# Rescheduling the MLP: a sixth seven-product up-projection block, and down-projections of the last two blocks split into two K halves

A Trainium2 kernel in Tile, reviewed for correctness before it was run.

## The reference

~~~python
import jax, jax.numpy as jnp
from jax import lax
import numpy as np
D_MODEL = 2048
BATCH = 1
SEQ = 256
DEPTH = 2
N_MIXERS = 2
HEAD_DIM = 128
EPS = 1e-6
FOX_HEADS = D_MODEL // HEAD_DIM
FOX_BLOCK = 128
DIL_PATTERNS = ((128, 1), (512, 4), (2048, 16))
N_GROUPS = len(DIL_PATTERNS)
DIL_SPAN = 128
DIL_HEADS = D_MODEL // (2 * HEAD_DIM)
DIL_V_DIM = D_MODEL // DIL_HEADS
ALIBI_MAX_EXP = 8.0
D_FF = 4 * D_MODEL
N_FOX_LAYERS = (DEPTH + 1) // 2
N_DIL_LAYERS = DEPTH // 2
kernel_name = "fox_dilated_hybrid_trunk"
def rms_norm(x, g):
    xf = x.astype(jnp.float32)
    y = xf * lax.rsqrt(jnp.mean(xf * xf, axis=-1, keepdims=True) + EPS)
    return (y * g.astype(jnp.float32)).astype(x.dtype)
def sq_relu_mlp(h, w_up, w_down):
    a = jax.nn.relu(h @ w_up)
    return (a * a) @ w_down
def fox_attention(h, w_in, b_f, q_gain, k_gain, w_out):
    B, S, _ = h.shape
    H, dh = FOX_HEADS, HEAD_DIM
    proj = h @ w_in
    q, k, v, f = jnp.split(proj, [H * dh, 2 * H * dh, 3 * H * dh], axis=-1)
    q = rms_norm(q.reshape(B, S, H, dh), q_gain)
    k = rms_norm(k.reshape(B, S, H, dh), k_gain)
    v = v.reshape(B, S, H, dh)
    log_f = jax.nn.log_sigmoid((f + b_f).astype(jnp.float32))
    c = jnp.cumsum(log_f, axis=1)
    c_keys = jnp.transpose(c, (0, 2, 1))
    nb = S // FOX_BLOCK
    qb = jnp.moveaxis(q.reshape(B, nb, FOX_BLOCK, H, dh), 1, 0)
    cb = jnp.moveaxis(c.reshape(B, nb, FOX_BLOCK, H), 1, 0)
    kpos = jnp.arange(S)
    scale = dh ** -0.5
    def one_block(args):
        i, q_i, c_i = args
        s = jnp.einsum('bqhd,bkhd->bhqk', q_i, k, preferred_element_type=jnp.float32) * scale
        s = s + jnp.transpose(c_i, (0, 2, 1))[..., None] - c_keys[:, :, None, :]
        qpos = i * FOX_BLOCK + jnp.arange(FOX_BLOCK)
        causal = kpos[None, :] <= qpos[:, None]
        s = jnp.where(causal, s, -jnp.inf)
        p = jax.nn.softmax(s, axis=-1)
        return jnp.einsum('bhqk,bkhd->bqhd', p.astype(v.dtype), v)
    o = lax.map(one_block, (jnp.arange(nb), qb, cb))
    o = jnp.moveaxis(o, 0, 1).reshape(B, S, H * dh)
    return o @ w_out
def dilated_group(q, k, v, slopes, r):
    B, S, H, dh = q.shape
    L = S // r
    nb = -(-L // DIL_SPAN)
    Lp = nb * DIL_SPAN
    def to_blocks(t):
        t = t.reshape((B, L, r) + t.shape[2:])
        t = jnp.moveaxis(t, 2, 1)
        t = jnp.pad(t, [(0, 0), (0, 0), (0, Lp - L)] + [(0, 0)] * (t.ndim - 3))
        return t.reshape((B, r, nb, DIL_SPAN) + t.shape[3:])
    def with_prev(t):
        prev = jnp.pad(t, [(0, 0), (0, 0), (1, 0)] + [(0, 0)] * (t.ndim - 3))[:, :, :-1]
        return jnp.concatenate([prev, t], axis=3)
    def from_blocks(t):
        t = t.reshape((B, r, Lp) + t.shape[4:])[:, :, :L]
        t = jnp.moveaxis(t, 1, 2)
        return t.reshape((B, S) + t.shape[3:])
    qb = to_blocks(q)
    kw = with_prev(to_blocks(k))
    vw = with_prev(to_blocks(v))
    s = jnp.einsum('brnqhd,brnkhd->brnhqk', qb, kw, preferred_element_type=jnp.float32) * dh ** -0.5
    qi = jnp.arange(DIL_SPAN)[:, None]
    kj = jnp.arange(2 * DIL_SPAN)[None, :]
    delta = qi + DIL_SPAN - kj
    blk = jnp.arange(nb)[:, None, None]
    valid = (delta >= 0) & (delta <= DIL_SPAN) & ((blk > 0) | (kj >= DIL_SPAN))
    alibi = -slopes.astype(jnp.float32)[:, None, None] * (delta * r).astype(jnp.float32)
    s = jnp.where(valid[None, None, :, None], s + alibi, -jnp.inf)
    m = jnp.max(s, axis=-1)
    p = jnp.exp(s - m[..., None])
    den = jnp.sum(p, axis=-1)
    num = jnp.einsum('brnhqk,brnkhd->brnqhd', p, vw.astype(jnp.float32))
    return (from_blocks(jnp.swapaxes(m, 3, 4)),
            from_blocks(jnp.swapaxes(den, 3, 4)),
            from_blocks(num))
def dilated_attention(h, w_in, q_gain, k_gain, w_out):
    B, S, _ = h.shape
    G, H, dh, dv = N_GROUPS, DIL_HEADS, HEAD_DIM, DIL_V_DIM
    proj = h @ w_in
    q, k, v = jnp.split(proj, [G * H * dh, 2 * G * H * dh], axis=-1)
    q = rms_norm(q.reshape(B, S, G, H, dh), q_gain[:, None, :])
    k = rms_norm(k.reshape(B, S, G, H, dh), k_gain[:, None, :])
    v = v.reshape(B, S, H, dv)
    slopes = jnp.exp2(-ALIBI_MAX_EXP * jnp.arange(1, G * H + 1, dtype=jnp.float32) / (G * H)).reshape(G, H)
    ms, dens, nums = [], [], []
    for g, (window, r) in enumerate(DIL_PATTERNS):
        m_g, den_g, num_g = dilated_group(q[:, :, g], k[:, :, g], v, slopes[g], r)
        ms.append(m_g); dens.append(den_g); nums.append(num_g)
    m_all = jnp.stack(ms, 0)
    w = jnp.exp(m_all - jnp.max(m_all, axis=0, keepdims=True))
    den = jnp.sum(w * jnp.stack(dens, 0), axis=0)
    num = jnp.sum(w[..., None] * jnp.stack(nums, 0), axis=0)
    o = (num / den[..., None]).reshape(B, S, H * dv).astype(h.dtype)
    return o @ w_out
def setup_inputs(seed: int = 0) -> dict:
    key = jax.random.key(seed)
    ks = jax.random.split(key, 16)
    D = D_MODEL
    nrm = lambda k, shape, fan_in: jax.random.normal(k, shape, jnp.float32) * fan_in ** -0.5
    x = jax.random.normal(ks[0], (BATCH, SEQ, D), jnp.float32)
    fox_qkv = nrm(ks[1], (N_FOX_LAYERS, D, 3 * FOX_HEADS * HEAD_DIM), D)
    fox_fg = 0.1 * nrm(ks[2], (N_FOX_LAYERS, D, FOX_HEADS), D)
    fox_w_in = jnp.concatenate([fox_qkv, fox_fg], axis=-1)
    fox_b_f = 3.0 + 0.1 * jax.random.normal(ks[3], (N_FOX_LAYERS, FOX_HEADS), jnp.float32)
    fox_q_gain = 1.0 + 0.02 * jax.random.normal(ks[4], (N_FOX_LAYERS, HEAD_DIM), jnp.float32)
    fox_k_gain = 1.0 + 0.02 * jax.random.normal(ks[5], (N_FOX_LAYERS, HEAD_DIM), jnp.float32)
    fox_w_out = nrm(ks[6], (N_FOX_LAYERS, FOX_HEADS * HEAD_DIM, D), FOX_HEADS * HEAD_DIM)
    dil_cols = 2 * N_GROUPS * DIL_HEADS * HEAD_DIM + DIL_HEADS * DIL_V_DIM
    dil_w_in = nrm(ks[7], (N_DIL_LAYERS, D, dil_cols), D)
    dil_q_gain = 1.0 + 0.02 * jax.random.normal(ks[8], (N_DIL_LAYERS, N_GROUPS, HEAD_DIM), jnp.float32)
    dil_k_gain = 1.0 + 0.02 * jax.random.normal(ks[9], (N_DIL_LAYERS, N_GROUPS, HEAD_DIM), jnp.float32)
    dil_w_out = nrm(ks[10], (N_DIL_LAYERS, DIL_HEADS * DIL_V_DIM, D), DIL_HEADS * DIL_V_DIM)
    mix_norm_g = 1.0 + 0.02 * jax.random.normal(ks[11], (DEPTH, D), jnp.float32)
    mlp_norm_g = 1.0 + 0.02 * jax.random.normal(ks[12], (DEPTH, D), jnp.float32)
    mlp_w_up = nrm(ks[13], (DEPTH, D, D_FF), D)
    mlp_w_down = nrm(ks[14], (DEPTH, D_FF, D), D_FF)
    return {"x": x, "fox_w_in": fox_w_in, "fox_b_f": fox_b_f, "fox_q_gain": fox_q_gain,
            "fox_k_gain": fox_k_gain, "fox_w_out": fox_w_out, "dil_w_in": dil_w_in,
            "dil_q_gain": dil_q_gain, "dil_k_gain": dil_k_gain, "dil_w_out": dil_w_out,
            "mix_norm_g": mix_norm_g, "mlp_norm_g": mlp_norm_g,
            "mlp_w_up": mlp_w_up, "mlp_w_down": mlp_w_down}
def reference(x, fox_w_in, fox_b_f, fox_q_gain, fox_k_gain, fox_w_out, dil_w_in,
              dil_q_gain, dil_k_gain, dil_w_out, mix_norm_g, mlp_norm_g, mlp_w_up, mlp_w_down):
    for i in range(DEPTH):
        j = i // N_MIXERS
        h = rms_norm(x, mix_norm_g[i])
        if i % N_MIXERS == 0:
            mix = fox_attention(h, fox_w_in[j], fox_b_f[j], fox_q_gain[j], fox_k_gain[j], fox_w_out[j])
        else:
            mix = dilated_attention(h, dil_w_in[j], dil_q_gain[j], dil_k_gain[j], dil_w_out[j])
        x = x + mix.astype(x.dtype)
        h = rms_norm(x, mlp_norm_g[i])
        x = x + sq_relu_mlp(h, mlp_w_up[i], mlp_w_down[i]).astype(x.dtype)
    return x
_drawn_inputs = setup_inputs
def setup_inputs(seed=0):
    import zlib
    import numpy as np
    out = dict(_drawn_inputs(seed))
    spreads = {}
    factors = {'fox_b_f': 23.272,
     'fox_q_gain': 8.0,
     'fox_k_gain': 8.0,
     'dil_q_gain': 8.0,
     'dil_k_gain': 8.0,
     'mix_norm_g': 4.687}
    for name, (base, spread) in spreads.items():
        noise = np.random.default_rng([zlib.crc32(name.encode()), seed]).standard_normal(out[name].shape)
        drawn = base * np.exp(spread * noise) if base else spread * noise
        out[name] = __import__('jax').numpy.asarray(drawn.astype(out[name].dtype))
    for name, factor in factors.items():
        out[name] = (out[name] * factor).astype(out[name].dtype)
    return out
~~~

## The kernel before

This version passed the check below.

Parts that the change does not touch are left out, as marked.

~~~python
import math
from contextlib import ExitStack
import concourse.bass as bass
import concourse.tile as tile
from concourse import mybir
from concourse.masks import make_identity
from concourse._compat import with_exitstack
F32 = mybir.dt.float32
F32R = mybir.dt.float32r
I32 = mybir.dt.int32
AF = mybir.ActivationFunctionType
ALU = mybir.AluOpType
AX = mybir.AxisListType
PSUM = bass.MemoryType.PSUM
P = 128
D = 2048
S = 256
NT = S // P
NC = 512
NX = D // NC
KC = D // P
DFF = 4 * D
FH = 16
DH = 8
EPS = 1e-6
BIG = 1e30
SCALE = 128.0 ** -0.5
DILATION = (1, 4, 16)
SPAN = 128
N_SLOPES = 3 * DH
RAW_BUFS = 5
W_BUFS = 5
W_SUB = 2
RAW_SUB = 2
PARTS = ((0, 12), (12, 16))
OUT_PARTS = ((0, 12), (12, 14), (14, 16))
S_BUFS = 5
LAST_DOWN_PARTS = ((0, 8), (8, 12), (12, 16))
HC = NC // 2
PRODUCTS = (((0, 1, 5), (1, 0, 0)), ((2, 0, 1), (3, 1, 3)), ((4, 0, 2), (5, 1, 6)))
SUM_TAGS = ("kh3", "kl3", "kh4", "kl4", "kh5", "kl5", "q0", "q1", "q2", "qkw0", "qkw1", "qkw2", "pT", "t1")
WIDE = ((1, 0), (2, 0), (2, 2), (3, 0), (3, 2))
WIDE_AT = ((15, 19, 23, 27, 31, 34, 37, 39, 41, 42, 42, 43), (45, 47, 50, 53, 55, 58, 61, 63, 66, 67, 67, 68),
           (71, 74, 77, 79, 82, 85, 87, 90, 93, 93, 94, 95), (98, 101, 103, 106, 109, 111, 114, 117, 119, 119, 120, 120),
           (122, 125, 127, 130, 133, 135, 138, 141, 143, 143, 144, 145))
UP_ALONE = ((2, 3), (2, 3), (), ())
def wide_slots():
    for (b, n), at in zip(WIDE, WIDE_AT):
        for pr in range(KC // 2):
            yield at[pr], (b, n, 0, pr)
            yield at[pr], (b, n, 1, pr)
            yield at[pr] + (2 if at[pr] == WIDE_AT[0][0] else 1), (b, n, 2, pr)
        for pr in range(0, KC // 2, 2):
            yield at[KC // 2 + pr // 2], (b, n, 3, pr)
class Jobs:
    def __init__(self):
        self.now = 0
        self.live = []
        self.done = set()
        self.running = False
        self.each_step = None
    def spawn(self, gen):
        self.live.append([self.now, None, gen])
        if not self.running:
            self._run()
    def _run(self):
        self.running = True
        for job in list(self.live):
            while job[0] <= self.now and (job[1] is None or job[1] in self.done):
                try:
                    got = next(job[2])
                except StopIteration:
                    self.live.remove(job)
                    break
                if isinstance(got, int):
                    job[0], job[1] = self.now + got, None
                    if not got:
                        continue
                else:
                    job[1] = got
        self.running = False
    def tick(self):
        self.now += 1
# ... lines 84 to 88 left out
    def need(self, key):
        tries = 0
        while key not in self.done:
            self.tick()
            tries += 1
            assert tries < 10000, key
@with_exitstack
def trunk(ctx: ExitStack, tc, x, fox_w_in, fox_b_f, fox_q_gain, fox_k_gain, fox_w_out, dil_w_in,
# ... lines 97 to 100 left out
    shift = [0]
    def clear(steps):
        return steps + (jobs.now + steps + 1 + shift[0]) % 2
    def pin():
        traced = nc.cur_bb.bb.instructions
        at = len(traced)
        while at and traced[at - 1] is not pinned["last"]:
            at -= 1
        for i in traced[at:]:
            before = pinned.get(i.engine)
            if before is not None:
                tc.add_manual_dep(
# ... lines 113 to 115 left out
            pinned[i.engine] = i
        pinned["last"] = traced[-1]
    const = ctx.enter_context(tc.tile_pool(name="const", bufs=1))
    act = ctx.enter_context(tc.tile_pool(name="act", bufs=1))
    wpool = ctx.enter_context(tc.tile_pool(name="wpool", bufs=1))
    work = ctx.enter_context(tc.tile_pool(name="work", bufs=1))
    small = ctx.enter_context(tc.tile_pool(name="small", bufs=8))
    dram = ctx.enter_context(tc.tile_pool(name="dram", bufs=1, space=bass.MemoryType.DRAM))
    ps_acc = ctx.enter_context(tc.tile_pool(name="ps_acc", bufs=2, space=PSUM))
    ps_tp = ctx.enter_context(tc.tile_pool(name="ps_tp", bufs=2, space=PSUM))
    ps_sc = ctx.enter_context(tc.tile_pool(name="ps_sc", bufs=2, space=PSUM))
    warm = small.tile([P, 1], F32, tag="warm", name="warm", bufs=1)
    pinned["last"] = nc.gpsimd.memset(warm, 0.0).ins
    jobs.each_step = pin
    ident = const.tile([P, P], F32, name="ident")
    make_identity(nc, ident)
    mhalf = const.tile([P, 8], F32, name="mhalf")
    nc.gpsimd.memset(mhalf, -0.5)
    spare = ps_acc.tile([P, NC], F32, tag="acc0", name="spare")
    zeros = work.tile([P, P], F32R, tag="w", name="zeros", bufs=6)
# ... lines 136 to 140 left out
    gain = const.tile([P, 4 * KC + 8], F32, name="gain")
    MLP_G, FOX_G, DIL_G = 2 * KC + 8, 2 * KC, 2 * KC + 2
    def gain_rows(name, sources):
        rows = work.tile([2 * KC + 8, P], F32, tag="s", name=name, bufs=S_BUFS)
# ... lines 145 to 149 left out
    def gain_columns(name, rows, at):
        n = rows.shape[0]
        ps = ps_tp.tile([P, 512], F32, tag="tp", name=f"ps_{name}")
# ... lines 153 to 155 left out
    xt = [act.tile([P, NT, NC], F32, tag=f"x{n}", name=f"x{n}") for n in range(NX)]
    xv = x[0].rearrange("(t p) d -> p t d", p=P)
    bf = const.tile([P, FH], F32, name="bf")
    wfs = work.tile([P, KC, 2 * FH], F32R, tag="t1", name="wfs")
    tables = {}
    def distances():
        di = work.tile([P, 3 * P], I32, tag="s", name="di", bufs=S_BUFS)
# ... lines 163 to 165 left out
    def more_constants():
        yield 5
        wf = work.tile([P, KC, FH], F32, tag="t2", name="wf")
# ... lines 169 to 182 left out
        mask = work.tile([P, 3 * P], F32, tag="t0", name="mask")
# ... lines 184 to 188 left out
    def dilation_tables():
# ... lines 190 to 192 left out
        df = work.tile([P, 3 * P], F32, tag="s", name="df", bufs=S_BUFS)
        nc.vector.tensor_copy(df, di)
        for g, r in enumerate(DILATION):
            t = work.tile([P, 3 * P], F32, tag=f"t{g}", name=f"dist{g}")
            ok = work.tile([P, 3 * P], F32, tag="s", name=f"ok{g}", bufs=S_BUFS)
# ... lines 198 to 201 left out
            if r > 1:
                ri = work.tile([P, 3 * P], I32, tag="s", name=f"ri{g}", bufs=S_BUFS)
# ... lines 204 to 224 left out
    def add(w, rows, cols):
        for r in range(rows[0], rows[1], RAW_SUB * P):
            units.append((len(plan), "rows"))
            plan.append(pair_of(w, r, cols))
            for slot in woven["due"].get(woven["count"], ()):
                add_slot(*slot)
            woven["count"] += 1
    def add_slot(w, c, what, pr):
        r = pr * RAW_SUB * P
        if what == 3:
            units.append((len(plan), "rows"))
            plan.append([((slice(0, RAW_SUB), slice(0, NC)),
                          w[r:r + 2 * RAW_SUB * P, c:c + NC].rearrange("(c q p) n -> p c q n", p=P, q=RAW_SUB)[:, :, 0])])
            return
        if what == 0:
            woven["at"] = len(plan)
            for first, by in ((0, NC), (NC, -NC)):
                corner = w[r:r + P, c + first:c + first + NC]
                rows, columns = corner.ap
                crosswise = bass.AP(corner.tensor, corner.offset, [rows, [rows[0] * P + by, RAW_SUB], columns])
                plan.append([((slice(0, RAW_SUB), slice(0, NC)), crosswise)])
        units.append((woven["at"] + 1, ("crossed", "differences", "sums")[what]))
    def add_group(*chunks, parts=PARTS):
        for a, b in parts:
            for w, cols in chunks:
                add(w, (a * P, b * P), cols)
    def add_out(w):
        add_group(*((w, [(n * NC, NC)]) for n in range(3)), parts=OUT_PARTS)
        for n in range(3, NX):
            add(w, (0, D), [(n * NC, NC)])
# ... lines 255 to 258 left out
    def add_mlp(l):
# ... lines 260 to 262 left out
        for b in range(4):
            if b == 0:
                add_group(*((mlp_w_up[l], [(n * NC, NC)]) for n in range(2)))
            for n in UP_ALONE[b]:
                add(mlp_w_up[l], (0, D), [(b * D + n * NC, NC)])
            down = mlp_w_down[l][b * D:(b + 1) * D]
            together = 3 if b == 3 else 0
            add_group(*((down, [(n * NC, NC)]) for n in range(together)), parts=LAST_DOWN_PARTS)
            for n in range(together, NX):
                add(down, (0, D), [(n * NC, NC)])
        woven["due"] = {}
    add_mlp(0)
    for q4 in range(4):
# ... lines 276 to 289 left out
    state = {"raw": 0, "split": 0, "done": 0}
    raws, splits = [], []
    def load():
        i = state["raw"]
        if i >= len(plan):
            return
        t = wpool.tile([P, RAW_SUB, NC], F32, tag="raw", name=f"raw{i}", bufs=RAW_BUFS)
        for (k, columns), src in plan[i]:
            hold(t)
            for rows in [slice(x, x + 1) for x in range(RAW_SUB)] if i == 1 else [None]:
                nc.sync.dma_start(t[:, k if rows is None else rows, columns], src if rows is None else src[:, rows])
        raws.append(t)
        state["raw"] += 1
    def split(parts=(slice(0, W_SUB),)):
        i = state["split"]
        if i >= len(units):
            return
        hi = wpool.tile([P, W_SUB, NC], F32R, tag="wh", name=f"wh{i}", bufs=W_BUFS)
        lo = wpool.tile([P, W_SUB, NC], F32R, tag="wl", name=f"wl{i}", bufs=W_BUFS)
        splits.append((hi, lo))
        state["split"] += 1
        for part in parts:
            split_part(i, part)
        if parts:
            next_load()
    def split_part(i, part):
        n, of = units[i]
        raw, (hi, lo) = raws[n], splits[i]
        if of == "crossed":
            quarters[:] = [work.tile([P, RAW_SUB, NC], F32, tag=x, name=f"{x}_{n}", bufs=1) for x in ("sd", "v")]
# ... lines 320 to 328 left out
    def next_load():
        n, of = units[state["split"] - 1]
        spent.update({"rows": (n,), "crossed": (n - 1, n)}.get(of, ()))
        while state["done"] in spent:
            state["done"] += 1
        while state["raw"] < min(len(plan), state["done"] + RAW_BUFS):
            load()
    def in_turn(w, apart=NC // 2):
# ... lines 337 to 339 left out
    def halves(t, apart=NC // 2):
        return t.rearrange("p (b h n) -> p b h n", n=apart, h=2)
    used = [0]
    turn = {"next": 0, "only": None}
    def sums(pool=ps_acc, tag=None):
        if tag is None:
            tag = f"acc{turn['next'] if turn['only'] is None else turn['only']}"
            turn["next"] = 1 - turn["next"]
        return [pool.tile([P, NC], F32, tag=tag, name=f"acc{used[0]}_{t}") for t in range(NT)]
    def product_steps(acc, keys, lhs, steps, post=None):
        for k in steps:
            jobs.need(keys(k))
            i = k % W_SUB
            hi, lo = (in_turn(w[:, i, :]) for w in splits[used[0]])
            ah, al = lhs(k)
            for t in range(NT):
                tok = slice(t * P, (t + 1) * P)
                first, last = k == 0, k == KC - 1
                nc.tensor.matmul(acc[t], ah[:, tok], hi, start=first, stop=False)
                nc.tensor.matmul(acc[t], ah[:, tok], lo, start=False, stop=False)
                nc.tensor.matmul(acc[t], al[:, tok], hi, start=False, stop=last)
            if post is not None and k == KC - 1:
                jobs.spawn(post(acc))
            if i == W_SUB - 1:
                used[0] += 1
                if "opening" not in issued:
                    split()
            jobs.tick()
            if i == W_SUB - 1 and woven["do"]:
                for slot in woven["due"].get(woven["count"], ()):
                    woven["do"](*slot)
                woven["count"] += 1
    def product(keys, lhs, post):
        acc = sums()
        at_once = turn["only"] is not None
        product_steps(acc, keys, lhs, range(KC), post if at_once else None)
        if not at_once:
            jobs.spawn(post(acc))
    def in_group(new, steps, posts, parts=PARTS):
        banks = []
        for a, b in parts:
            for n, post in enumerate(posts):
                if a == 0:
                    banks.append(new(n))
                steps(banks[n], range(a, b))
                if b == KC:
                    jobs.spawn(post(banks[n]))
    def last_product(keys, lhs, ready):
        parts = [(0, slice(0, NC)), (1, slice(0, S)), (1, slice(S, NC))]
        acc = sums() + [ps_tp.tile([P, NC], F32, tag="tp", name="last")]
        begin = used[0]
        steps = [(k, x) for k in range(KC // 2) for x in range(len(parts))]
        steps += [(k, x) for x in range(len(parts)) for k in range(KC // 2, KC)]
        for k, x in steps:
            jobs.need(keys(k))
            t, cols = parts[x]
            hi, lo = (in_turn(w[:, k % W_SUB, :])[:, 0, cols.start // 2:cols.stop // 2, :]
                      for w in splits[begin + k // W_SUB])
            ah, al = lhs(k)
            tok = slice(t * P, (t + 1) * P)
            first, last = k == 0, k == KC - 1
            to = acc[x][:, 0:cols.stop - cols.start]
            nc.tensor.matmul(to, ah[:, tok], hi, start=first, stop=False)
            nc.tensor.matmul(to, ah[:, tok], lo, start=False, stop=False)
            nc.tensor.matmul(to, al[:, tok], hi, start=False, stop=last)
            if last:
                ready(to, t, cols)
            if k < KC // 2 and x == len(parts) - 1:
                if k % W_SUB == W_SUB - 1:
                    split()
                jobs.tick()
    hT = {}
    rstd = {}
    def norm_begin(tag):
        rstd[tag] = small.tile([P, NT], F32, tag="rstd", name=f"rstd_{tag}", bufs=2)
        hT[tag] = [None] * (KC // 2)
        return small.tile([P, NT, NX], F32, tag="ssp", name=f"ssp_{tag}", bufs=2)
    def transposed_by_dma(tag, col, n):
        tiles = []
        for t in range(NT):
            if tag != "n2" and n == 2:
                if t == 0:
                    both = work.tile([P, 3, 3 * P], F32, tag="sd", name=f"turned_{tag}_{n}", bufs=1)
                tile_ = both.rearrange("p a b -> p (a b)")[:, t * NC:(t + 1) * NC]
            else:
                tile_ = work.tile([P, NC], F32, tag="w", name=f"turned_{tag}_{n}_{t}", bufs=6)
            blocks = dram.tile([4, 32, 4, P], F32, tag="blocks", name=f"blocks_{tag}_{n}_{t}", bufs=4)
# ... lines 427 to 436 left out
        for half in range(2):
            pr = n * 2 + half
            both = act.tile([P, 2, 2, S], F32R, tag="hT", name=f"hT_{tag}_{pr}", bufs=KC // 2)
            if tag != "n2":
                if n == NX - 1:
                    yield ("sums", tag, half)
                room = rooms[tag, pr] = room_for(f"{tag}_{pr}", pr)
                for i in range(2):
                    gc = gain[:, col + pr * 2 + i:col + pr * 2 + i + 1]
                    for t in range(NT):
                        src = tiles[t][0].rearrange("p (i b r) -> p b i r", i=4, b=4)[:, half * 2 + i]
                        nc.scalar.activation(room[i][:, t, :].rearrange("p (i r) -> p i r", i=4), src, AF.Copy, scale=gc)
                of = [(both[:, i, 1, :], room[i].rearrange("p t n -> p (t n)"), both[:, i, 0, :]) for i in range(2)]
                for _, whole, hi in of:
# ... lines 451 to 457 left out
            for i in range(2):
                gc = gain[:, col + pr * 2 + i:col + pr * 2 + i + 1]
                for t in range(NT):
                    src = tiles[t][0].rearrange("p (i b r) -> p b i r", i=4, b=4)[:, half * 2 + i]
                    hi, lo = (both[:, i, x, t * P:(t + 1) * P].rearrange("p (i r) -> p i r", i=4) for x in range(2))
                    nc.scalar.activation(hi, src, AF.Copy, scale=gc)
                    nc.vector.scalar_tensor_tensor(lo, src, gc, hi.bitcast(F32), ALU.mult, ALU.subtract)
            hT[tag][pr] = both
# ... lines 466 to 468 left out
    def room_for(name, pr):
        if pr == 4 or pr == 5:
            both = work.tile([P, 2, 2, P], F32, tag="vw" if pr == 4 else "t1", name=f"room_{name}", bufs=1)
            return both[:, 0], both[:, 1]
        tags = {2: ("bias", "bias"), 3: ("t0", "t2")}.get(pr, ("s", "s"))
        return [work.tile([P, 2, P], F32, tag=of, name=f"room_{name}_{i}", bufs={"s": S_BUFS, "bias": 2}.get(of, 1))
                for i, of in enumerate(tags)]
    def token_sums(tag):
        for pr in range(KC // 2):
            yield (tag, pr)
            yield clear(2 if pr < 4 else 6)
            first, second = rooms[tag, pr]
            a22, a11, a21 = first[:, 1, :], second[:, 0, :], second[:, 1, :]
            nc.vector.tensor_add(a21, a21, a22)
            nc.vector.tensor_sub(a11, a11, a21)
            nc.vector.tensor_add(first, first, a11.unsqueeze(1).to_broadcast([P, 2, P]))
            yield 1 if pr < 4 else 3
            if pr < KC // 2 - 1:
                hi, lo = (work.tile([P, 4, P], F32R, tag=SUM_TAGS[2 * pr + x], name=f"sums_{tag}_{pr}_{x}", bufs=1)
                          for x in range(2))
                of = [(hi[:, 0:2], lo[:, 0:2], first), (hi[:, 2:4], lo[:, 2:4], second)]
            else:
                hi, lo, last = (work.tile([P, 3, P], F32R, tag="s", name=f"sums_{tag}_{pr}_{x}", bufs=S_BUFS) for x in range(3))
# ... lines 492 to 501 left out
    def norm_chain(tag, col, n, ssp, wait, later):
# ... lines 503 to 505 left out
        else:
            for half in range(2):
                pr = n * 2 + half
                both = act.tile([P, 2, 2, S], F32R, tag="hT", name=f"hT_{tag}_{pr}", bufs=KC // 2)
                for i, (pool, of) in enumerate(((ps_tp, "tp"), (ps_sc, "sc"))):
                    pt = pool.tile([P, S], F32, tag=of, name=f"ptx_{tag}_{pr}_{i}")
# ... lines 512 to 524 left out
        for t in range(NT):
            junk = work.tile([P, NC], F32, tag="vw" if tag in ("n0", "n2") else "w", name=f"junk_{tag}_{n}_{t}",
# ... lines 527 to 529 left out
        if n == NX - 1:
            for m in range(NX):
                yield (tag, "n", m)
            ms = small.tile([P, NT], F32, tag="ms", name=f"ms_{tag}", bufs=2)
            rstd[tag, 2] = small.tile([P, NT], F32, tag="rstd2", name=f"rstd2_{tag}", bufs=2)
# ... lines 535 to 547 left out
    def qk_chain(acc, tag, key, parts):
        yield (tag, "rstd")
        sq = []
        for t in range(NT):
            s = work.tile([P, NC], F32, tag="w", name=f"sq_{key}_{t}", bufs=6)
            nc.scalar.activation(halves(s), by_column(acc[t]), AF.Square, scale=rstd[tag][:, t:t + 1])
            sq.append(s)
        ss = small.tile([P, NT, 4], F32, tag="ss", name=f"ss_{key}")
# ... lines 556 to 558 left out
        rq = small.tile([P, NT, 4], F32, tag="rq", name=f"rq_{key}")
# ... lines 560 to 562 left out
        for t in range(NT):
            nc.vector.tensor_scalar_mul(rq[:, t, :], rq[:, t, :], rstd[tag][:, t:t + 1])
            q = work.tile([P, 4, P], F32, tag="w", name=f"qn_{key}_{t}", bufs=6)
# ... lines 566 to 570 left out
            blocks = dram.tile([4, 32, 4, P], F32, tag="blocks", name=f"blocks_{key}_{t}", bufs=4)
# ... lines 572 to 612 left out
    def pv(pt_sb, vt, cols, o_hi, o_lo, name, apart):
        for i, c in enumerate(cols):
            if i:
                yield 1
            po = ps_sc.tile([P, 512], F32, tag="sc", name=f"po_{name}_{i}")
# ... lines 618 to 627 left out
    def p_turned(p, name, landing):
        turned = work.tile([P, 4, 3, 32], F32, tag="s", name=f"turned_{name}", bufs=S_BUFS)
        nc.vector.transpose(turned.rearrange("p j b r -> p b j r"), p.rearrange("p (b j c) -> p b j c", b=3, c=32))
        blocks = dram.tile([4, 32, 4, 3 * 32], F32, tag="pblocks", name=f"pblocks_{name}", bufs=4)
# ... lines 632 to 638 left out
    def p_split(turned, name):
        both = work.tile([P, 2, S], F32R, tag="pT", name=f"pT_{name}", bufs=1)
# ... lines 641 to 647 left out
    def heads_pairs(name, slot):
        whole = work.tile([P, 2, 2, P], F32, tag=f"qkw{slot}", name=f"{name}w", bufs=1)
        q = work.tile([P, 2, 2, P], F32R, tag=f"q{slot}", name=f"{name}q", bufs=1)
        k = [work.tile([P, 2, S], F32R, tag=f"k{x}{slot + 3}", name=f"{name}k{x}", bufs=1) for x in "hl"]
        return (whole[:, 0], q[:, 0], q[:, 1]), (whole[:, 1], *k)
    def values(name):
        whole = work.tile([P, NC], F32, tag="vw", name=f"{name}w", bufs=1)
        both = work.tile([P, 2, NC], F32R, tag="v", name=f"{name}hl", bufs=1)
# ... lines 656 to 663 left out
    c_q = const.tile([P, NT, FH], F32, name="c_q")
    negc = dram.tile([FH, 3 * P], F32, tag="negc", name="negc", bufs=1)
    def gate(tag):
        pf = ps_sc.tile([2 * FH, 2 * S], F32, tag="sc", name="pf")
# ... lines 668 to 671 left out
    def gate_chain(tag, pf):
        yield (tag, "rstd")
        tri = work.tile([P, P], F32, tag="s", name="tri", bufs=S_BUFS)
# ... lines 675 to 677 left out
        ones = work.tile([P, P], F32, tag="s", name="ones", bufs=S_BUFS)
        nc.gpsimd.memset(ones, 1.0)
        f = work.tile([2 * FH, S], F32, tag="s", name="g_f", bufs=S_BUFS)
# ... lines 681 to 683 left out
        pft = ps_sc.tile([P, NT, 2 * FH], F32, tag="sc", name="pft")
        for t in range(NT):
            nc.tensor.transpose(pft[:, t, :], f[:, t * P:(t + 1) * P], ident[:2 * FH, :2 * FH])
        z = small.tile([P, NT, FH], F32, tag="g_z", name="g_z", bufs=1)
# ... lines 688 to 691 left out
        neg = small.tile([P, NT, FH], F32, tag="g_n", name="g_n", bufs=1)
        nc.vector.tensor_scalar(neg, z, -1.0, None, ALU.mult)
        nc.vector.tensor_tensor(neg, neg, z, ALU.min)
        e = small.tile([P, NT, FH], F32, tag="g_e", name="g_e", bufs=1)
        nc.scalar.activation(e, neg, AF.Exp)
        yield 1
        u = small.tile([P, NT, FH], F32, tag="g_u", name="g_u", bufs=1)
# ... lines 699 to 701 left out
        u2 = small.tile([P, NT, FH], F32, tag="g_u2", name="g_u2", bufs=1)
        nc.vector.tensor_mul(u2, u, u)
        s = small.tile([P, NT, FH], F32, tag="g_s", name="g_s", bufs=1)
# ... lines 705 to 709 left out
        lf = small.tile([P, NT, FH], F32, tag="g_lf", name="g_lf", bufs=1)
        nc.vector.scalar_tensor_tensor(lf, s, -2.0, z, ALU.mult, ALU.add)
        yield 10
        pc = ps_sc.tile([P, NT, FH], F32, tag="sc", name="pc")
# ... lines 714 to 718 left out
        pct = ps_sc.tile([FH, S], F32, tag="sc", name="pct")
        for t in range(NT):
            nc.tensor.transpose(pct[:, t * P:(t + 1) * P], c_q[:, t, :], ident)
        ct = work.tile([FH, 3 * P], F32, tag="s", name="g_ct", bufs=S_BUFS)
# ... lines 723 to 726 left out
    def fox_head(j, hh, qT, kT, vt):
# ... lines 728 to 735 left out
        bias = work.tile([P, 3 * P], F32, tag="bias", name=f"bias{h}", bufs=2)
# ... lines 737 to 743 left out
        ps = ps_sc.tile([P, 512], F32, tag="sc", name=f"sc_f{h}")
        for t in range(NT):
            scores(ps, t, qT[hh // 2], kT[hh // 2], hh % 2)
        s = work.tile([P, 3 * P], F32, tag="s", name=f"s_f{h}", bufs=S_BUFS)
        nm = small.tile([P, NT], F32, tag="nm", name=f"nm_f{h}")
        den = small.tile([P, NT], F32, tag="den", name=f"den_f{h}")
# ... lines 750 to 767 left out
        if ("f", j) not in oT:
            oT["f", j] = tuple(
                act.tile([P, 4, S], F32R, tag=f"aT{x}", name=f"oTf{x}_{h}", bufs=KC // 4) for x in "hl")
# ... lines 771 to 773 left out
    def dil_head(q4, i, qTs, kTs, vt):
# ... lines 775 to 778 left out
        s = work.tile([P, 3, 3 * P], F32, tag="sd", name=f"sd{h}", bufs=1)
        for g in range(3):
            yield ("table", g)
            ps = ps_sc.tile([P, 512], F32, tag="sc", name=f"sc_d{h}_{g}")
# ... lines 783 to 788 left out
        nm = small.tile([P, NT], F32, tag="nm", name=f"nm_d{h}")
        den = small.tile([P, NT], F32, tag="den", name=f"den_d{h}")
        spans = [slice(0, P), slice(P, 3 * P)]
        for t in range(NT):
            nc.vector.tensor_reduce(nm[:, t:t + 1], s[:, :, spans[t]], AX.XY, ALU.max, negate=True)
        yield 2
        for t in range(NT):
# ... lines 796 to 799 left out
        p = work.tile([P, 3 * P], F32, tag="s", name=f"p_d{h}", bufs=S_BUFS)
# ... lines 801 to 808 left out
        if ("d", q4) not in oT:
            oT["d", q4] = tuple(
                act.tile([P, 4, S], F32R, tag=f"aT{x}", name=f"oTd{x}_{h}", bufs=KC // 4) for x in "hl")
# ... lines 812 to 814 left out
    def dilated(tag):
        for q4 in range(4):
            qTs, kTs = zip(*(heads_pairs(f"d{q4}_{g}", g) for g in range(3)))
            vt = values(f"dv{q4}")
            def heads_post(g):
                return lambda acc: qk_chain(acc, tag, ("dqk", q4, g),
                                            [(0, 2, DIL_G + g, qTs[g]), (2 * P, 2, DIL_G + 3 + g, kTs[g])])
            def value_post(acc):
                return v_chain(acc, tag, ("dv", q4), vt)
            if q4 == 0:
                in_group(lambda n: sums(), lambda acc, ks: product_steps(acc, keys_h(tag), lhs_h(tag), ks),
                         [value_post, heads_post(0)])
            for g in range(1 if q4 == 0 else 0, 3):
                product(keys_h(tag), lhs_h(tag), heads_post(g))
            for i in range(2):
                jobs.spawn(dil_head(q4, i, qTs, kTs, vt))
            if q4:
                product(keys_h(tag), lhs_h(tag), value_post)
    def add_chain(acc, n, then, ready, scale, late):
        yield scale and (scale, "rstd") or 0
        for t in range(NT):
            at = halves(xt[n][:, t, :])
            if late:
                for h in range(2):
                    of, bufs = ("bias", 2) if t == 0 else (("t0", "t2")[h], 1)
                    y = work.tile([P, HC], F32, tag=of, name=f"y_{scale}_{n}_{t}_{h}_{used[0]}", bufs=bufs)
                    nc.scalar.activation(y, by_column(acc[t])[:, 0, h, :], AF.Copy, scale=rstd[scale, 2][:, t:t + 1])
                    nc.gpsimd.dma_start(xt[n][:, t, h * HC:h * HC + HC], y, accum_op=ALU.add)
                continue
            if scale:
                nc.vector.scalar_tensor_tensor(at, by_column(acc[t]), rstd[scale, 2][:, t:t + 1], at, ALU.mult, ALU.add)
            else:
                nc.vector.tensor_add(at, at, by_column(acc[t]))
            if ready is not None:
                ready(n, t)
        if then is not None:
            jobs.spawn(then(n))
        yield 0
    def final_add(n, tag):
        def ready(acc, t, cols):
            at = halves(xt[n][:, t, :])[:, 0, :, cols.start // 2:cols.stop // 2]
            sums = acc.rearrange("p (n h) -> p h n", h=2)
            nc.vector.scalar_tensor_tensor(at, sums, rstd[tag, 2][:, t:t + 1], at, ALU.mult, ALU.add)
            dst = out[0][t * P:(t + 1) * P, n * NC:(n + 1) * NC].rearrange("p (h n) -> p h n", h=2)
            (nc.scalar if cols.start else nc.sync).dma_start(dst[:, :, cols.start // 2:cols.stop // 2], at)
        return ready
    def out_proj(keys, lhs, then=None, ready=None, scale=None, group=0, parts=OUT_PARTS, late=False):
        posts = [lambda acc, n=n: add_chain(acc, n, then, ready, scale, late) for n in range(NX)]
        if group:
            in_group(lambda n: sums(*(() if n < 2 else (ps_sc, "sc") if scale else (ps_tp, "tp"))),
                     lambda acc, ks: product_steps(acc, keys(0), lhs, ks), posts[0:group], parts)
        for n in range(group, NX):
            if ready is not None and n == NX - 1:
                last_product(keys(n), lhs, final_add(n, scale))
            else:
                product(keys(n), lhs, posts[n])
    def store(n, t):
        nc.sync.dma_start(out[0][t * P:(t + 1) * P, n * NC:(n + 1) * NC], xt[n][:, t, :])
    def up_chain(acc, key, n, aT):
        yield 0
        rows = [work.tile([P, NC], F32, tag="w", name=f"a_{key}_{n}_{t}", bufs=6) for t in range(NT)]
# ... lines 876 to 882 left out
    def turn_up(squared, key, n, aT, free=None, behind=None):
# ... lines 884 to 890 left out
        for t in range(NT):
            tiles.append(work.tile([P, NC], F32, tag="w", name=f"turned_{key}_{n}_{t}", bufs=6))
            held.append(dram.tile([4, 32, 4, P], F32, tag="held", name=f"held_{key}_{n}_{t}", bufs=16))
# ... lines 894 to 903 left out
        for t in range(NT):
            yield 1
            back.append(work.tile([P, NC], F32, tag="w", name=f"back_{key}_{n}_{t}", bufs=6))
# ... lines 907 to 912 left out
        hi, lo = (act.tile([P, 4, S], F32R, tag=f"aT{x}", name=f"aT{x}_{key}_{n}", bufs=KC // 4) for x in "hl")
        jobs.done.add((key, "room", n))
        parts = []
        for t in range(NT):
            src = back[t].rearrange("p (i b r) -> p b i r", i=4, b=4)
            ah, al = (x[:, :, t * P:(t + 1) * P].rearrange("p b (i r) -> p b i r", i=4) for x in (hi, lo))
            nc.scalar.copy(ah, src)
            parts.append((al, src, ah))
            if t:
                al, src, ah = parts[t - 1]
                nc.vector.tensor_sub(al, src, ah.bitcast(F32))
            yield 1
        al, src, ah = parts[-1]
        nc.vector.tensor_sub(al, src, ah.bitcast(F32))
        aT[n] = (hi, lo)
        jobs.done.add((key, n))
    def wide_chain(banks, tag, b, n, aT):
        key = f"{tag}a{b}"
        yield 0
        tiles = [work.tile([P, NC], F32, tag="w" if i != 1 else "vw", name=f"c_{key}_{n}_{i}", bufs=6 if i != 1 else 1)
# ... lines 933 to 954 left out
        first = work.tile([P, NC], F32, tag="w", name=f"c_{key}_{n}_3", bufs=6)
        nc.scalar.activation(halves(first), p1, AF.Relu)
        yield clear(1)
        if (b, n) == WIDE[-1]:
            jobs.done.add((tag, "halves"))
        yield from turn_up(squared(first, tiles[1]), key, n, aT, (tag, "free", b - 1, n))
    def slot_steps(tag, banks, what, pr, then):
        hi, lo = splits[used[0]]
        for bank, i, a, of in [(0, i, 4, pr + i) for i in range(2)] if what == 3 else [(*x, pr) for x in PRODUCTS[what]]:
            wh, wl = (in_turn(w[:, i, :]) for w in (hi, lo))
# ... lines 965 to 968 left out
            alone = {"skip_group_check": bank == 0}
            nc.tensor.matmul(banks[bank], ah, wh, start=what < 3 and of == 0, stop=False, **alone)
            nc.tensor.matmul(banks[bank], ah, wl, start=False, stop=False, **alone)
            nc.tensor.matmul(banks[bank], al, wh, start=False, stop=of == KC // 2 - 1, **alone)
        then()
        used[0] += 1
        split()
        shift[0] ^= 1
        jobs.tick()
    def mlp(tag, **after):
        aTs = [{} for b in range(4)]
        banks = []
        def one(b, n, what, pr):
            if pr == 0 and what in (0, 2):
                pools = ((ps_acc, f"acc{1 - turn['only']}"),) if what else ((ps_tp, "tp"), (ps_sc, "sc"))
                banks[2 * what:] = [pool.tile([P, NC], F32, tag=of, name=f"wide_{tag}_{b}_{n}_{of}{i}")
                                    for pool, of in pools for i in range(2)]
            if what < 3:
                jobs.need(("sums", tag, pr))
            def then():
                if what == 2 and pr == KC // 2 - 1:
                    jobs.spawn(wide_chain(list(banks), tag, b, n, aTs[b]))
                if what == 3 and pr == KC // 2 - 2:
                    jobs.reach((f"{tag}a{b}", "crossed", n))
            slot_steps(tag, banks, what, pr, then)
        jobs.spawn(token_sums(tag))
        woven.update(count=0, do=one, due={})
        for at, slot in wide_slots():
            woven["due"].setdefault(at, []).append(slot)
        for b in range(4):
            key = f"{tag}a{b}"
            aT = aTs[b]
            posts = [lambda acc, n=n, key=key, aT=aT: up_chain(acc, key, n, aT) for n in range(4)]
            if b == 0:
                only = turn["next"]
                in_group(lambda n: sums(), lambda acc, ks: product_steps(acc, keys_h(tag), lhs_h(tag), ks), posts[0:2])
                turn["only"] = only
            for n in UP_ALONE[b]:
                product(keys_h(tag), lhs_h(tag), posts[n])
            def chunks(n):
                def at(k):
                    if n == NX - 1:
                        jobs.done.add((tag, "free", b, k // 4 - 1))
                    return key, k // 4
                return at
            if b == 3:
                turn.update(next=turn["only"], only=None)
            out_proj(chunks,
                     lambda k: (aT[k // 4][0][:, k % 4, :], aT[k // 4][1][:, k % 4, :]),
                     scale=tag, group=3 if b == 3 else 0, parts=LAST_DOWN_PARTS, **(after if b == 3 else {"late": True}))
            jobs.done.add((tag, "free", b, NX - 1))
        woven["do"] = None
    def normed(tag, col, wait=lambda n: 2, later=lambda n: 2):
        ssp = norm_begin(tag)
        return lambda n: norm_chain(tag, col, n, ssp, wait(n), later(n))
    first = normed("n0", 0, lambda n: (0, 3, 5, 9)[n], lambda n: (13, 12, 9, 7)[n])
    first_raw = wpool.tile([P, RAW_SUB, NC], F32, tag="raw", name="raw0", bufs=RAW_BUFS)
    first_w = fox_w_in[0][0:RAW_SUB * P, 0:NC].rearrange("(c p) n -> p c n", p=P)
# ... lines 1027 to 1038 left out
    load()
    issued["paced"] = True
    for what in (lambda: load_x(1), load, load, lambda: load_x(2), load):
        what()
    gain_columns("g_mix", mix_rows, 0)
    row_blocks = [slice(i, i + 1) for i in range(W_SUB)]
    split(())
    split_part(0, row_blocks[0])
    jobs.spawn(first(0))
    split_part(0, row_blocks[1])
    next_load()
# ... lines 1050 to 1052 left out
    del issued["paced"]
    issued["opening"] = True
    def opening():
        yield 1
# ... lines 1057 to 1066 left out
        del issued["opening"]
        while state["split"] - used[0] < W_BUFS:
            yield 4
            split()
    for n in range(1, NX):
        jobs.spawn(first(n))
    jobs.spawn(opening())
    jobs.spawn(more_constants())
    tag = "n0"
    for j in range(4):
        qT, kT = zip(*(heads_pairs(f"f{j}_{i}", i) for i in range(2)))
        vt = values(f"fv{j}")
        product(keys_h(tag), lhs_h(tag), lambda acc: qk_chain(
            acc, tag, ("fq", j), [(0, 2, FOX_G, qT[0]), (2 * P, 2, FOX_G, qT[1])]))
        if j == 0:
            jobs.need("wf")
            gate(tag)
        product(keys_h(tag), lhs_h(tag), lambda acc: qk_chain(
            acc, tag, ("fk", j), [(0, 2, FOX_G + 1, kT[0]), (2 * P, 2, FOX_G + 1, kT[1])]))
        for hh in range(4):
            jobs.spawn(fox_head(j, hh, qT, kT, vt))
        product(keys_h(tag), lhs_h(tag), lambda acc: v_chain(acc, tag, ("fv", j), vt))
    out_proj(lambda n: lambda k: ("of", k),
             lambda k: (oT["f", k // 4][0][:, k % 4, :], oT["f", k // 4][1][:, k % 4, :]),
             normed("n1", MLP_G), group=3)
    jobs.spawn(dilation_tables())
    mlp("n1", then=normed("n2", KC))
# ... lines 1094 to 1100 left out
_INS = ["x", "fox_w_in", "fox_b_f", "fox_q_gain", "fox_k_gain", "fox_w_out", "dil_w_in", "dil_q_gain",
        "dil_k_gain", "dil_w_out", "mix_norm_g", "mlp_norm_g", "mlp_w_up", "mlp_w_down"]
_OUTS = [((1, 256, 2048), "float32")]
def kernel(**inputs):
# ... lines 1105 to 1111 left out
    for name in _INS:
        a = _np.ascontiguousarray(inputs[name])
        arrays[f"in_{name}_dram"] = a
        args.append(nc.dram_tensor(f"in_{name}_dram", a.shape, _mybir.dt.from_np(a.dtype), kind="ExternalInput").ap())
    for i, (shape, dtype) in enumerate(_OUTS):
        dt = _mybir.dt.from_np(_np.dtype(dtype))
        args.append(nc.dram_tensor(f"out_{i}_dram", shape, dt, kind="ExternalOutput").ap())
# ... lines 1119 to 1124 left out
~~~

## The change

The change moves the remaining plain up-projection of MLP block 1 onto the seven-product (Strassen-Winograd) path and respaces all wide slots in `WIDE_AT`. To give the later wide blocks time to finish, the down-projections of blocks 2 and 3 first run K steps 0 to 7 for three or four column chunks. Those partial sums are added into the residual by accumulating DMA, and steps 8 to 15 run afterwards. `product_steps` takes an explicit first and last step and `last_product` an explicit first step, so that PSUM groups open and close on the right matmul; `in_group` takes its banks at the first of its `parts`.

~~~diff
--- before.py
+++ after.py
@@ -34,17 +34,19 @@
 RAW_SUB = 2
 PARTS = ((0, 12), (12, 16))
 OUT_PARTS = ((0, 12), (12, 14), (14, 16))
 S_BUFS = 5
-LAST_DOWN_PARTS = ((0, 8), (8, 12), (12, 16))
+LAST_DOWN_PARTS = ((8, 12), (12, 16))
 HC = NC // 2
 PRODUCTS = (((0, 1, 5), (1, 0, 0)), ((2, 0, 1), (3, 1, 3)), ((4, 0, 2), (5, 1, 6)))
 SUM_TAGS = ("kh3", "kl3", "kh4", "kl4", "kh5", "kl5", "q0", "q1", "q2", "qkw0", "qkw1", "qkw2", "pT", "t1")
-WIDE = ((1, 0), (2, 0), (2, 2), (3, 0), (3, 2))
-WIDE_AT = ((15, 19, 23, 27, 31, 34, 37, 39, 41, 42, 42, 43), (45, 47, 50, 53, 55, 58, 61, 63, 66, 67, 67, 68),
-           (71, 74, 77, 79, 82, 85, 87, 90, 93, 93, 94, 95), (98, 101, 103, 106, 109, 111, 114, 117, 119, 119, 120, 120),
-           (122, 125, 127, 130, 133, 135, 138, 141, 143, 143, 144, 145))
-UP_ALONE = ((2, 3), (2, 3), (), ())
+WIDE = ((1, 0), (1, 2), (2, 0), (2, 2), (3, 0), (3, 2))
+WIDE_AT = ((15, 19, 23, 26, 29, 31, 34, 36, 38, 39, 39, 40), (42, 44, 47, 49, 51, 53, 55, 57, 59, 60, 60, 61),
+           (63, 65, 67, 69, 71, 73, 75, 77, 79, 79, 80, 80), (82, 84, 87, 89, 91, 93, 95, 97, 99, 99, 100, 100),
+           (102, 103, 105, 107, 109, 111, 113, 115, 117, 117, 118, 119), (120, 122, 124, 127, 129, 131, 133, 135, 136, 137, 138, 139))
+UP_ALONE = ((2, 3), (), (), ())
+HALVED = (0, 0, 3, 4)
+HALF = KC // 2
 def wide_slots():
     for (b, n), at in zip(WIDE, WIDE_AT):
         for pr in range(KC // 2):
             yield at[pr], (b, n, 0, pr)
@@ -266,11 +268,13 @@
             for n in UP_ALONE[b]:
                 add(mlp_w_up[l], (0, D), [(b * D + n * NC, NC)])
             down = mlp_w_down[l][b * D:(b + 1) * D]
             together = 3 if b == 3 else 0
+            for n in range(HALVED[b]):
+                add(down, (0, D // 2), [(n * NC, NC)])
             add_group(*((down, [(n * NC, NC)]) for n in range(together)), parts=LAST_DOWN_PARTS)
             for n in range(together, NX):
-                add(down, (0, D), [(n * NC, NC)])
+                add(down, (D // 2 if n < HALVED[b] else 0, D), [(n * NC, NC)])
         woven["due"] = {}
     add_mlp(0)
     for q4 in range(4):
         heads = [[(c, 2 * P), (3 * DH * P + c, 2 * P)] for c in (g * DH * P + q4 * 2 * P for g in range(3))]
@@ -345,21 +349,21 @@
         if tag is None:
             tag = f"acc{turn['next'] if turn['only'] is None else turn['only']}"
             turn["next"] = 1 - turn["next"]
         return [pool.tile([P, NC], F32, tag=tag, name=f"acc{used[0]}_{t}") for t in range(NT)]
-    def product_steps(acc, keys, lhs, steps, post=None):
+    def product_steps(acc, keys, lhs, steps, post=None, begin=0, end=KC - 1):
         for k in steps:
             jobs.need(keys(k))
             i = k % W_SUB
             hi, lo = (in_turn(w[:, i, :]) for w in splits[used[0]])
             ah, al = lhs(k)
             for t in range(NT):
                 tok = slice(t * P, (t + 1) * P)
-                first, last = k == 0, k == KC - 1
+                first, last = k == begin, k == end
                 nc.tensor.matmul(acc[t], ah[:, tok], hi, start=first, stop=False)
                 nc.tensor.matmul(acc[t], ah[:, tok], lo, start=False, stop=False)
                 nc.tensor.matmul(acc[t], al[:, tok], hi, start=False, stop=last)
-            if post is not None and k == KC - 1:
+            if post is not None and k == end:
                 jobs.spawn(post(acc))
             if i == W_SUB - 1:
                 used[0] += 1
                 if "opening" not in issued:
@@ -368,44 +372,44 @@
             if i == W_SUB - 1 and woven["do"]:
                 for slot in woven["due"].get(woven["count"], ()):
                     woven["do"](*slot)
                 woven["count"] += 1
-    def product(keys, lhs, post):
+    def product(keys, lhs, post, steps=range(KC)):
         acc = sums()
         at_once = turn["only"] is not None
-        product_steps(acc, keys, lhs, range(KC), post if at_once else None)
+        product_steps(acc, keys, lhs, steps, post if at_once else None, steps[0], steps[-1])
         if not at_once:
             jobs.spawn(post(acc))
     def in_group(new, steps, posts, parts=PARTS):
         banks = []
         for a, b in parts:
             for n, post in enumerate(posts):
-                if a == 0:
+                if (a, b) == parts[0]:
                     banks.append(new(n))
                 steps(banks[n], range(a, b))
                 if b == KC:
                     jobs.spawn(post(banks[n]))
-    def last_product(keys, lhs, ready):
+    def last_product(keys, lhs, ready, begin):
         parts = [(0, slice(0, NC)), (1, slice(0, S)), (1, slice(S, NC))]
         acc = sums() + [ps_tp.tile([P, NC], F32, tag="tp", name="last")]
-        begin = used[0]
-        steps = [(k, x) for k in range(KC // 2) for x in range(len(parts))]
-        steps += [(k, x) for x in range(len(parts)) for k in range(KC // 2, KC)]
+        at, half = used[0], (begin + KC) // 2
+        steps = [(k, x) for k in range(begin, half) for x in range(len(parts))]
+        steps += [(k, x) for x in range(len(parts)) for k in range(half, KC)]
         for k, x in steps:
             jobs.need(keys(k))
             t, cols = parts[x]
             hi, lo = (in_turn(w[:, k % W_SUB, :])[:, 0, cols.start // 2:cols.stop // 2, :]
-                      for w in splits[begin + k // W_SUB])
+                      for w in splits[at + (k - begin) // W_SUB])
             ah, al = lhs(k)
             tok = slice(t * P, (t + 1) * P)
-            first, last = k == 0, k == KC - 1
+            first, last = k == begin, k == KC - 1
             to = acc[x][:, 0:cols.stop - cols.start]
             nc.tensor.matmul(to, ah[:, tok], hi, start=first, stop=False)
             nc.tensor.matmul(to, ah[:, tok], lo, start=False, stop=False)
             nc.tensor.matmul(to, al[:, tok], hi, start=False, stop=last)
             if last:
                 ready(to, t, cols)
-            if k < KC // 2 and x == len(parts) - 1:
+            if k < half and x == len(parts) - 1:
                 if k % W_SUB == W_SUB - 1:
                     split()
                 jobs.tick()
     hT = {}
@@ -857,18 +861,23 @@
             nc.vector.scalar_tensor_tensor(at, sums, rstd[tag, 2][:, t:t + 1], at, ALU.mult, ALU.add)
             dst = out[0][t * P:(t + 1) * P, n * NC:(n + 1) * NC].rearrange("p (h n) -> p h n", h=2)
             (nc.scalar if cols.start else nc.sync).dma_start(dst[:, :, cols.start // 2:cols.stop // 2], at)
         return ready
-    def out_proj(keys, lhs, then=None, ready=None, scale=None, group=0, parts=OUT_PARTS, late=False):
+    def out_proj(keys, lhs, then=None, ready=None, scale=None, group=0, parts=OUT_PARTS, late=False, halved=0):
         posts = [lambda acc, n=n: add_chain(acc, n, then, ready, scale, late) for n in range(NX)]
+        for n in range(halved):
+            product(keys(0), lhs, lambda acc, n=n: add_chain(acc, n, None, None, scale, True), range(HALF))
         if group:
+            if halved:
+                turn.update(next=1 - turn["only"], only=None)
             in_group(lambda n: sums(*(() if n < 2 else (ps_sc, "sc") if scale else (ps_tp, "tp"))),
-                     lambda acc, ks: product_steps(acc, keys(0), lhs, ks), posts[0:group], parts)
+                     lambda acc, ks: product_steps(acc, keys(0), lhs, ks, begin=parts[0][0]), posts[0:group], parts)
         for n in range(group, NX):
+            begin = HALF if n < halved else 0
             if ready is not None and n == NX - 1:
-                last_product(keys(n), lhs, final_add(n, scale))
+                last_product(keys(n), lhs, final_add(n, scale), begin)
             else:
-                product(keys(n), lhs, posts[n])
+                product(keys(n), lhs, posts[n], range(begin, KC))
     def store(n, t):
         nc.sync.dma_start(out[0][t * P:(t + 1) * P, n * NC:(n + 1) * NC], xt[n][:, t, :])
     def up_chain(acc, key, n, aT):
         yield 0
@@ -1010,13 +1019,12 @@
                     if n == NX - 1:
                         jobs.done.add((tag, "free", b, k // 4 - 1))
                     return key, k // 4
                 return at
-            if b == 3:
-                turn.update(next=turn["only"], only=None)
             out_proj(chunks,
                      lambda k: (aT[k // 4][0][:, k % 4, :], aT[k // 4][1][:, k % 4, :]),
-                     scale=tag, group=3 if b == 3 else 0, parts=LAST_DOWN_PARTS, **(after if b == 3 else {"late": True}))
+                     scale=tag, group=3 if b == 3 else 0, parts=LAST_DOWN_PARTS, halved=HALVED[b],
+                     **(after if b == 3 else {"late": True}))
             jobs.done.add((tag, "free", b, NX - 1))
         woven["do"] = None
     def normed(tag, col, wait=lambda n: 2, later=lambda n: 2):
         ssp = norm_begin(tag)
~~~

## The check

The check is the build for the chip, then a run in the instruction-level simulator with its race detector on. The run must end, and the outputs must be finite and agree with the reference within bounds. The ways it can end:

A. it passes
B. a data race: two accesses to the same memory (SBUF, PSUM or DRAM) that nothing orders, a PSUM bank conflict among them
C. a semaphore race: a wait that different increments can meet, or an increment or clear that is not ordered with a wait and can change what the wait sees
D. deadlock or hang: instructions wait on each other for ever, whether the build finds the cycle, the simulator stops, or the run times out
E. NaN or inf turns up in an output or on the way
F. wrong values: finite, but they differ from the reference by more than the check allows
G. a read of memory that was never written or still holds another tile's data, or an access out of bounds
H. the build refuses the kernel: no space, an operand or instruction that the hardware rules do not allow, or a check of the builder such as low-precision accumulation
I. the chip stops the program with an error

## The review, before the run

**Plan order against use order.** One unit is two K steps.
- Block 2 plans three half chunks, then three second halves, then one full chunk. `out_proj` consumes them in that order.
- Block 3 plans four halves, then groups (8,12) and (12,16) over three chunks, then the second half of chunk 3. This also matches.
- One MLP now has 64+32+32+32 = 160 row units. Blocks start at units 0, 64, 96 and 128. Safe.

**PSUM flags.** `first, last = k == begin, k == end` opens and closes each half. The group passes `begin=parts[0][0]` = 8, and `last_product` starts at 8. No group lacks a start. This matters because, per the skill page "PSUM — Partial Sum Buffer", a group without the first flag adds to stale data where an earlier matmul left the bits set. Safe.

**`last_product` indices.** `half` is 12 and it uses splits `at` to `at+3`, all issued within `W_BUFS` = 5. Safe.

**Accumulator banks.** Block 3's halves stay on `acc{only}`. The group then takes `acc{1-only}`, `acc{only}` and `sc`. `turn['only']` becomes None only after unit 143, and the last wide allocation is at unit 121. Safe.

**`need` keys.**
- (1,2) is crossed at 61 and needed at 68.
- (2,2) is crossed at 100 and needed at 108.
- (3,0) is crossed at 119 and needed at 128.
- (3,2) is crossed at 139 and needed at 144.
- The `free` keys come from chunk 3. In blocks 0 to 2 it still walks all 16 steps, after every other reader. Safe.

**Residual.** Both halves touch `xt[n]` through tracked tiles, so the accumulating DMAs and the later vector add are ordered. The `y_` names differ through `used[0]`.

**Bank 0 of the wide product.** `what == 3` accumulates into bank 0, which already holds a product that the other outputs also need raw. Earlier groups leave at least one row unit between the last `what == 2` slot and the first `what == 3` slot. The new sixth group has `135, 136`, so both fall at unit 136, one tick apart. This is right only if `wide_chain` copies bank 0 at spawn or within one tick. The opening `yield 0` suggests so, but the copy is in omitted lines. If it came later, values would be wrong.

**Tags `t0` and `t2` (least trust).** The four block 3 halves call `add_chain(..., True)`. For t = 1 this allocates `y` from `("t0", "t2")[h]`, one buffer each. `dilation_tables`, spawned before `mlp("n1")`, puts `dist0` and `dist2` in the same tags. The `dil_head` jobs that wait on `("table", g)` presumably read them throughout dilated attention.

The tables must wait until the wide sums release `t1`. The signal for that looks like `jobs.done.add((tag, "halves"))`, set by the last wide chain; its consumer is not shown.
- Before: the last late add came at unit 143, the (3,2) crossing finished at 145, and `halves` followed. `y` preceded `dist0`, and block 3 had no late add.
- After: crossing finishes at 139, and `yield clear(1)` puts `halves` one or two ticks later, around unit 140. The late adds come at the ends of units 131, 135, 139 and 143. Chunk 3's add is thus six or seven ticks after `halves`.

Unless the omitted start of `dilation_tables` waits that long, `dist0` is written to `t0` before `y_n1_3_1_0`. That `y` then waits for `dist0` to be released by the dilated heads. The heads need the `n2` norm, which needs `xt[3]` including this `y`. `pin()` also fixes ScalarE's order, so nothing can step around it. That is a slot cycle, found at build.

The second MLP is not exposed, because its tables are dead by then.

**Other tags.** `w`, `vw`, `sd`, `v` and `held` keep the same per-chain use. Consecutive chains do not overlap in slots (40→42, 61→63, 80→82, 100→102, 119→120). No new SBUF tag appears. Numerics gain one extra fp32 add per early half, besides the sums and differences of the seven-product path that block 1's chunks 2 and 3 now take.

Chances: A 0.33, B 0.02, C 0.01, D 0.50, E 0.01, F 0.09, G 0.01, H 0.02, I 0.01.

Forecast: D

## The result

The version deadlocked.

~~~text
DeadlockException: Deadlock detected!
Tile y_n1_3_1_0_439_9544 (needed by I-9545, InstActivation from kernel.py::845) is waiting for a slot of tag 't0' of pool 'work' (bufs=1); all of that tag's slots are held by dist0_9505.
Tile raw401_9554 (needed by I-9555, InstDMACopy from kernel.py::304) is waiting for a slot of tag 'raw' of pool 'wpool' (bufs=5); all of that tag's slots are held by raw396_9414, raw397_9432, raw398_9461, raw399_9491, raw400_9520.
If the tiles on a line above must be live at the same time, raise bufs= for their tag or give some of them another tag.
  line 1127, in kernel: with _tile.TileContext(nc) as tc:
~~~

## The repair

A later version passed the same check. Against the failing version:

~~~diff
--- before.py
+++ after.py
@@ -862,18 +862,19 @@
             dst = out[0][t * P:(t + 1) * P, n * NC:(n + 1) * NC].rearrange("p (h n) -> p h n", h=2)
             (nc.scalar if cols.start else nc.sync).dma_start(dst[:, :, cols.start // 2:cols.stop // 2], at)
         return ready
     def out_proj(keys, lhs, then=None, ready=None, scale=None, group=0, parts=OUT_PARTS, late=False, halved=0):
         posts = [lambda acc, n=n: add_chain(acc, n, then, ready, scale, late) for n in range(NX)]
         for n in range(halved):
             product(keys(0), lhs, lambda acc, n=n: add_chain(acc, n, None, None, scale, True), range(HALF))
         if group:
             if halved:
+                jobs.done.add((scale, "halves"))
                 turn.update(next=1 - turn["only"], only=None)
             in_group(lambda n: sums(*(() if n < 2 else (ps_sc, "sc") if scale else (ps_tp, "tp"))),
                      lambda acc, ks: product_steps(acc, keys(0), lhs, ks, begin=parts[0][0]), posts[0:group], parts)
         for n in range(group, NX):
             begin = HALF if n < halved else 0
             if ready is not None and n == NX - 1:
                 last_product(keys(n), lhs, final_add(n, scale), begin)
             else:
                 product(keys(n), lhs, posts[n], range(begin, KC))
@@ -958,20 +959,18 @@
                 for f in (AF.Relu, AF.Square):
                     nc.scalar.activation(rows[t], rows[t], f)
                 return rows[t]
             return of
         jobs.spawn(turn_up(squared(tiles[0], tiles[2]), key, n + 1, aT, (tag, "free", b - 1, n + 1), (key, "room", n)))
         yield (key, "crossed", n)
         first = work.tile([P, NC], F32, tag="w", name=f"c_{key}_{n}_3", bufs=6)
         nc.scalar.activation(halves(first), p1, AF.Relu)
         yield clear(1)
-        if (b, n) == WIDE[-1]:
-            jobs.done.add((tag, "halves"))
         yield from turn_up(squared(first, tiles[1]), key, n, aT, (tag, "free", b - 1, n))
     def slot_steps(tag, banks, what, pr, then):
         hi, lo = splits[used[0]]
         for bank, i, a, of in [(0, i, 4, pr + i) for i in range(2)] if what == 3 else [(*x, pr) for x in PRODUCTS[what]]:
             wh, wl = (in_turn(w[:, i, :]) for w in (hi, lo))
             if a < 4:
                 ah, al = (x[a] for x in sumT[tag, of])
             else:
                 ah, al = (hT[tag][of][:, a % 2, x, (a - 4) // 2 * P:((a - 4) // 2 + 1) * P] for x in range(2))
~~~

## Which parts matter

Each of these was run through the same check:

- only the part of the repair at lines 871 to 871 (from `turn.update(next=1 - turn["only"], only=None)`) of the failing version: deadlocked, as before
- only the part of the repair at lines 967 to 968 (from `if (b, n) == WIDE[-1]:`) of the failing version: was refused by the build ("AssertionError: ('od', 0) /   line 388, in in_group: steps(banks[n], range(a, b)) /   line 873, in <lambda>: lambda acc, ks: product_steps(acc, keys(0), lhs, ks, begin=parts[0][0]), posts[0:group], parts)")

## Why

**The fault.** The change adds late residual adds to block 3 but leaves the signal that frees tags `t0` and `t2` for the distance tables tied to the last wide chain, which the new `WIDE_AT` ends before the fourth of those adds. `out_proj` now runs `for n in range(halved): product(keys(0), lhs, lambda acc, n=n: add_chain(acc, n, None, None, scale, True), range(HALF))`. With `HALVED = (0, 0, 3, 4)`, block 3 makes four such adds. For t = 1, `add_chain` takes `y` from `("t0", "t2")[h]`, one buffer each. `dilation_tables` puts `dist0` and `dist2` in the same tags. The signal is `if (b, n) == WIDE[-1]: jobs.done.add((tag, "halves"))`.

**Which trip.** The name `y_n1_3_1_0_439` means scale `n1`, chunk 3, t = 1, h = 0, `used[0]` = 439. The fox layer uses 4·3·8 + 32 = 128 units. The six wide blocks use 6·(3·8 + 4) = 168. That leaves 439 − 128 − 168 = 143, the last row unit of block 3's fourth half (units 140 to 143). `post` is spawned before `used[0] += 1`, so 143 is exact.

**Order.** The last `what == 3` slot of (3,2) comes after row unit 139. `yield clear(1)` lasts one or two ticks, so `halves` fires around unit 140. The adds of chunks 0 to 2, at units 131, 135 and 139, precede it; only chunk 3's follows. In code order `dist0_9505` therefore comes first and `y_…_9544` after it.

`y` waits for `dist0` to be released. The dilated heads, which wait on `("table", g)`, hold it. They need the `n2` norm. That norm needs `xt[3]`, and `xt[3]` needs this `y`. Nothing can move.

Before the change the last late add came at unit 143 and the crossing at 145. Block 3 had no late add, so every `y` of this MLP preceded `dist0`.

**The second tool line.** `raw401_9554` is a weight load numbered after the blocked `y`. It reads as the weight stream stopping behind the stall. The repair changes nothing about `raw`, and the version passes.

**The repair.** It removes the signal from `wide_chain` and puts `jobs.done.add((scale, "halves"))` after the four half products, under `if halved:`. `if group:` limits this to block 3. `add_chain` runs at spawn, so all four `y` sets are traced before the tables may begin. The sums in `t1` stay protected: they belong to pair 6, and their last reader is the `what == 2` slot of (3,2) at unit 134.

This is a cure. Buffers and values are unchanged, and only the order is corrected.

**The partial runs.**
- Adding the new signal alone deadlocked as before, because the old signal still fires first.
- Removing the old signal alone failed with `AssertionError: ('od', 0)`. The dilated outputs never arrive without `halves`, so the tables' path does wait on it.
- Both parts are needed.

The PSUM start and stop flags, `last_product`, the bank alternation and the `135, 136` slot spacing are the same in the passing version and play no part.

**Not settled.** The start of `dilation_tables` and the heads' reads of `dist0` are left out, so the exact step at which `dist0` was traced is inferred from the numbers. Whether `dist2` would have blocked `t2` next is not shown. Giving the late `y` tiles tags of their own might also work (not run).

## On a chip

No program reaches the chip, because the build raises the exception while it assigns slots. If the same waits were emitted, the kernel would stop for ever: the skill page "Debugging Trainium Hangs" lists an unsatisfiable set of dependencies as a cause of hangs. No chip run is shown.

## The review in hindsight

The review was right and named the waiting tile, apart from its counter, before the run: "`dist0` is written to `t0` before `y_n1_3_1_0`". The deciding step was to compare two schedules. One was the unit at which `halves` fires, about 140 now against just after 145 before. The other was the unit of the last late add, 143 in both versions. That singled out chunk 3, and the tool's `439` confirms it.

Its stated condition, "Unless the omitted start of `dilation_tables` waits that long", rested on lines that are left out and was marked as such.

It spent some doubt on bank 0 and the `135, 136` spacing. The repaired version keeps that spacing and passes, so the spacing was not a fault; the copy that the review made its condition is in omitted lines.

The remark that the second MLP "is not exposed" is consistent with the passing repair, but no run tests it separately.

## What to carry to other kernels

When a schedule is retimed, list every signal that hands a single-buffer tag from one use to another. Recompute, in code order, the last use before the signal and the first use after it. A new use of an old tag, here late adds in one more block, can fall behind a signal that was safely late before. A signal tied to one event (the last wide chain) should be moved to follow every use it is meant to cover. Adding a second, later signal does not help while the early one still fires, as the partial run showed.
